# A change to a kernel

A Trainium2 kernel in raw Bass. Each change is traced through the code before it is run; then its result is given, and at the end why.

## The inputs

From the reference program:

~~~python
D_MODEL = 1024
BATCH = 1
SEQ = 256
DEPTH = 2
N_MIXERS = 2
HEAD_DIM = 64
N_HEADS = D_MODEL // HEAD_DIM
MIX_WIDTH = N_HEADS * HEAD_DIM
N_KV_A = max(1, N_HEADS // 8)
N_KV_B = max(1, N_HEADS // 4)
WINDOW = 128
MOBA_BLOCK = 256
MOBA_TOPK = 3
MOBA_Q_CHUNK = 16
ROPE_THETA = 10000.0
NORM_EPS = 1e-5
NEG = -1e30
N_LAYERS_A = (DEPTH + 1) // 2
N_LAYERS_B = DEPTH // 2
IN_A = 2 * MIX_WIDTH + 2 * N_KV_A * HEAD_DIM
IN_B = 2 * MIX_WIDTH + 2 * N_KV_B * HEAD_DIM
N_ATTN_HEADS = 8
N_KV_HEADS = 2
GQA_GROUP = N_ATTN_HEADS // N_KV_HEADS
ATTN_WIDTH = N_ATTN_HEADS * HEAD_DIM
KV_WIDTH = N_KV_HEADS * HEAD_DIM
ROPE_DIM = HEAD_DIM // 4
ROPE_THETA_2 = 500000.0
DILATED_PATTERNS = ((128, 1), (512, 4), (2048, 16))
ATTN_BLOCK = 128
SSM_HEAD_DIM = 64
SSM_HEADS = 16
SSM_INNER = SSM_HEADS * SSM_HEAD_DIM
SSM_GROUPS = 2
D_STATE = 128
CONV_WIDTH = 4
CHUNK = 128
CONV_CH = SSM_INNER + 2 * SSM_GROUPS * D_STATE
MIX_WIDTH_2 = ATTN_WIDTH + SSM_INNER
Q_END = ATTN_WIDTH
def setup_inputs(seed=0):
    out = dict(first_inputs(seed))
    for name, value in second_inputs(seed + 1).items():
        if name != "x":
            out[name + "_2"] = value
    return out
def setup_inputs(seed=0):
    import zlib
    import numpy as np
    out = dict(_drawn_inputs(seed))
    spreads = {}
    factors = {'norm_g': 4.859,
     'conv_b_2': 4.152,
     'ssm_norm_2': 2.849,
     'norm_ffn_2': 3.151,
     'final_norm_2': 2.86}
    for name, (base, spread) in spreads.items():
        noise = np.random.default_rng([zlib.crc32(name.encode()), seed]).standard_normal(out[name].shape)
        drawn = base * np.exp(spread * noise) if base else spread * noise
        out[name] = __import__('jax').numpy.asarray(drawn.astype(out[name].dtype))
    for name, factor in factors.items():
        out[name] = (out[name] * factor).astype(out[name].dtype)
    return out
~~~

## The kernel

This version passes the check below. Parts that the changes do not touch are left out, as marked.

~~~python
import math
from contextlib import ExitStack
import numpy as np
import concourse.bass as bass
from concourse import mybir
F32 = mybir.dt.float32
F32R = mybir.dt.float32r
BF16 = mybir.dt.bfloat16
I32 = mybir.dt.int32
ALU = mybir.AluOpType
ACT = mybir.ActivationFunctionType
AXX = mybir.AxisListType.X
S, D, P = 256, 1024, 128
M = S // P
KD = D // P
HD = 64
NEG = -1e30
BIG = 3e38
EPS = 1e-5
SCALE = HD ** -0.5
FF = 2816
KF = FF // P
# ... lines 23 to 29 left out
RAW, SPLIT = 3, 3
ANGLES_AT = (("rest", 10), ("chunk", 11), ("rest", 11), ("chunk", 12))
SINE_AT, TABLES_AT, ALOG_AT = 13, 21, 18
POOL_SPLITS = 6
POOL_BOTH = (2, 3)
AHEAD = 2
FIRST_ROWS_AT = 4
# ... lines 37 to 42 stand in the diff
QC = 3 * P
C_ID, C_U, C_CT = 0, P, 2 * P
C_COS, C_SIN, C_INV = C_CT + QC, C_CT + QC + 2 * HD, C_CT + QC + 4 * HD
C_KEEP = C_INV + 8
# ... lines 47 to 50 left out
def constants():
# ... lines 52 to 57 left out
    mult = [(d >= 0) * ((d <= 128).astype(np.float32) + (d % 4 == 0) + (d % 16 == 0)) for d in delta]
    for i, x in enumerate(mult):
# ... lines 60 to 72 left out
    for n, per in enumerate(seen):
        for i, x in enumerate(per):
# ... lines 75 to 77 left out
    for part in range(3):
        c[32 * part:32 * part + 32, C_SEL:] = np.eye(32)
    return c
class Step:
    def __init__(self, kind, i, *, loads=None, outs=None, needs=None, first=None, last=None, size=None,
                 buf=None, before=None, src=None, dst=None, k0=None, m=None, n=None, u=None, g=None, j=None,
                 t=None, q=None, bank=None, banks=None, obank=None, block=None, gain=None, added=None,
                 of=None, what=None, rstd=None, att=None, head=None, pair=None, half=None, p=None, pv=None,
                 oev=None, den=None, es=None, z=None, nkv=None, dt=None, kind_of=None, ev=None, rope=None,
# ... lines 87 to 92 stand in the diff
        self.bank, self.banks, self.obank, self.block = bank, banks, obank, block
        self.m, self.n, self.u, self.g, self.j, self.t, self.q, self.mg = m, n, u, g, j, t, q, mg
        self.gain, self.added, self.of, self.what, self.rstd = gain, added, of, what, rstd
        self.att, self.head, self.pair, self.half, self.p, self.pv = att, head, pair, half, p, pv
# ... lines 97 to 100 left out
class Bank:
    def __init__(self, at, before):
        self.at, self.before, self.freed = at, before, None
class Schedule:
    def __init__(self):
        self.steps, self.count, self.blocks, self.banks = [], {}, [], []
        self.parts, self.quarters, self.gains = 0, [], []
        self.soon, self.filled, self.added, self.turned, self.oturned = [], {}, {}, {}, {}
# ... lines 109 to 111 left out
    def step(self, kind, **of):
        s = Step(kind, self.count.get(kind, 0), **of)
        self.count[kind] = s.i + 1
        s.low_later = self.low_later
        self.steps.append(s)
        return s
    def bank(self):
        n = len(self.banks)
        b = Bank(n % NSCR, self.banks[n - NSCR] if n >= NSCR else None)
        assert b.before is None or b.before.freed is not None, "a bank is taken before it is freed"
        self.banks.append(b)
        return b
# ... lines 124 to 134 left out
    def chunk(self, loads, outs, needs, first, last, beside=()):
        order = [(b, wd, ts, m) for b, wd, ts in outs for m in range(M)]
        s = self.step("chunk", loads=loads, outs=order, needs=needs, first=first, last=last,
                      size=sum(x[0] for x in loads))
        self.goes_on(beside)
        assert self.step("rest", of=s).i == s.i
        if last:
            for b, _, _, m in order[:-1]:
                self.parts += 1
                b["ready"][m] = ("part", self.parts)
            order[-1][0]["ready"][M - 1] = ("chunk_tensor", s.i + 1)
        return s
    def two_chunks(self, pair, by_rows, beside, between):
        made = []
        for last, (loads, outs, needs) in enumerate(pair):
            order = [(b, wd, ts, m) for b, wd, ts in outs for m in range(M)]
            if by_rows:
                order = [order[0], order[2], order[1], order[3]]
            made.append(self.step("chunk", loads=loads, outs=order, needs=needs, first=False, last=bool(last),
                                  size=sum(x[0] for x in loads)))
        a, b = made
        a.due, b.due = [(a.i + AHEAD, 0)], [(a.i + AHEAD, 1)]
        for f in beside:
            f()
        self.step("rest", of=a).due = [(b.i + AHEAD, 0)]
        for f in between:
            f()
        self.step("rest", of=b).due = [(b.i + AHEAD, 1)]
        for o, _, _, m in b.outs[:-1]:
            self.parts += 1
# ... lines 165 to 170 stand in the diff
        self.quarters.append(None)
        return s
    def turn(self, src, dst, k0, m):
        b = self.bank()
        s = self.step("turn", src=src, dst=dst, k0=k0, m=m, bank=b)
        b.freed = (s, "vector")
# ... lines 177 to 180 left out
    def gain(self, src):
        if src is not None:
            self.loaded += 1
        g = {"src": src, "i": len(self.gains), "loaded": self.loaded, "users": [], "made": None}
        self.gains.append(g)
        return g
def attention(sc, n):
    a = sc.att
    quads = a["heads"] // 4
    if n:
        next(s for s in reversed(sc.steps) if s.kind in ("chunk", "rest")).low_waits = True
    by_vector, by_scalar = (BY_VECTOR, FLIP_BY_SCALAR) if quads == 4 else (BY_VECTOR_H, FLIP_BY_SCALAR_H)
    if 2 <= n <= quads + 1:
# ... lines 194 to 196 left out
        b.freed = (o, PARTS[o.kind][0])
# ... lines 198 to 209 left out
        sc.last_pv4 = a["pv"][-1]
# ... lines 211 to 221 left out
def add(sc, block, n, m):
    block["evac"][m] = sc.added[n, m] = sc.step("added", n=n, m=m, block=block)
# ... lines 224 to 227 left out
    sc.filled[n, m] = s
def turn_x(sc, n, *ms):
    for m in ms or range(M):
        sc.turned[n, m] = sc.turn(sc.filled[n, m], "x", 4 * n, m)
# ... lines 232 to 234 left out
    b.freed = (s, "vector")
    return s
def first_split(sc, of):
    sc.turned[of.n, of.m] = sc.step("first_split", of=of, n=of.n, m=of.m)
# ... lines 239 to 243 left out
    sc.rstd = sc.step("newton", what=what, before=a)
# ... lines 245 to 260 left out
        sc.rstd = sc.step("newton", what="both", before=a)
# ... lines 262 to 267 left out
def project_chunk(sc, w, cols, ks, block, first, last, beside=(), then=()):
# ... lines 269 to 274 left out
def halves(sc, w, cols, a=(), b=(), c=()):
# ... lines 276 to 279 left out
def out_product(sc, w, kt, beside, mid=False):
    sc.low_later = False
# ... lines 282 to 318 left out
        bk.freed = (s, "scalar")
# ... lines 320 to 324 left out
        bk.freed = (s, "scalar")
# ... lines 326 to 336 left out
        b.freed = (s, "vector")
# ... lines 338 to 340 left out
        sc.oturned[half, s.m] = sc.step("split_o", att=a, half=half, m=s.m, of=s)
# ... lines 342 to 346 left out
        sc.prob_readers, sc.last_pv4 = [None] * 4, None
    return a
def mixer_ab(sc, which, w_in, w_out, nkv, mid=False):
# ... lines 350 to 367 left out
        bk.freed = (s, "scalar")
# ... lines 369 to 371 left out
    sc.low_later = True
# ... lines 373 to 381 left out
        sc.gain_now = sc.gain(None)
# ... lines 383 to 391 left out
def hybrid(sc, layer, w, last_gain):
# ... lines 393 to 401 left out
        bk.freed = (s, "vector")
# ... lines 403 to 407 left out
    def back(j):
        b1, b2 = sc.bank(), sc.bank()
        s = sc.step("xback", j=j, banks=(b1, b2), conv=scan["silu", j + 1], sums=scan["sums"])
        b1.freed = b2.freed = (s, "scalar")
        scan["xback", j] = s
    def bback():
        b1, b2 = sc.bank(), sc.bank()
        s = sc.step("bback", banks=(b1, b2), conv=scan["silu", 0])
        b1.freed = b2.freed = (s, "scalar")
# ... lines 417 to 420 left out
        bk.freed = (scan["sums"], "vector")
# ... lines 422 to 424 left out
        bk.freed = (s, "scalar")
# ... lines 426 to 435 left out
        yb.freed = (y, "vector")
# ... lines 437 to 459 left out
        before = scan.get(f"soft{n - 1}")
        scan[f"soft{n}"] = sc.step(f"soft{n}", layer=layer, ev=ev, before=before)
    sc.low_later = True
# ... lines 463 to 486 left out
        sc.gain_now = sc.gain(("norm_ffn", layer))
# ... lines 488 to 496 left out
        for half in range(2):
# ... lines 498 to 507 left out
    sc.gain_now = sc.gain(last_gain)
    b0, b1 = sc.block(512), sc.block(512)
# ... lines 510 to 513 left out
    for j in range(KF // 2 - 2):
        if j == 1:
            hturn += [sc.turn(x, "h", 2 * x.u, 0) for x in pend]
        sc.chunk(*down(j), j == 0, False)
    ends = [down(KF // 2 - 2), down(KF // 2 - 1)]
    if layer == 0:
        def first_block_ends():
            for m in range(M):
                add(sc, b0, 0, m)
                times_gain(sc, 0, m)
        sc.two_chunks(ends, False, [first_block_ends], [lambda: turn_x(sc, 0, 0)])
        add(sc, b1, 1, 0)
        turn_x(sc, 0, 1)
        times_gain(sc, 1, 0)
        add(sc, b1, 1, 1)
        times_gain(sc, 1, 1)
        norm_goes_on(sc, False)
    else:
        def summed(n, m):
            add(sc, (b0, b1)[n], n, m)
            sc.step("square", n=n, m=m, added=sc.added[n, m])
        def scaled(n, m):
            return sc.step("scaled", n=n, m=m, gain=sc.gain_now)
        def first_rows_end():
            summed(0, 0)
            summed(1, 0)
            scaled(0, 0)
# ... lines 541 to 555 stand in the diff
    sc = Schedule()
    bk = sc.bank()
    s = sc.step("columns", bank=bk)
    bk.freed = (s, "vector")
# ... lines 560 to 576 left out
    sc.gain_now = sc.gain(("norm_g", 1))
# ... lines 578 to 580 left out
    hybrid(sc, 1, w["h"][1], ("final", 0))
    return sc
def due(s):
    if s.kind == "second_weights":
        return [(1, s.i)]
    if s.due is not None:
        return s.due
    if s.i < 2:
        return {("chunk", 0): [], ("rest", 0): [(2, 0)],
                ("chunk", 1): [(2, 1), (3, 0)], ("rest", 1): [(3, 1)]}[s.kind, s.i]
    return [(s.i + AHEAD, 0 if s.kind == "chunk" else 1)]
def half_of(c, half):
    return slice(half * c.size // 2, (half + 1) * c.size // 2)
PARTS = {
    "chunk": ("tensor", "scalar", "vector", "gpsimd"), "columns": ("tensor", "vector"), "first_turn": ("tensor", "vector"), "first_split": ("scalar", "vector"), "gained": ("vector",), "turn": ("tensor", "scalar", "vector"),
    "taps": ("tensor", "scalar"), "mid_gain": ("vector",), "square": ("scalar",), "row_square": ("scalar",), "meansq": ("vector", "gpsimd"), "newton": ("vector",), "added": ("vector",),
# ... lines 597 to 600 left out
    "flip4": ("tensor", "vector"), "scalar_flip4": ("tensor", "scalar"), "pv4": ("tensor",),
    "oev4": ("scalar",), "vector_oev4": ("vector",),  "sink": ("vector", "scalar"), "den": ("vector",), "gate": ("gpsimd",),
    "turn_gate": ("tensor", "vector"), "split_o": ("scalar", "vector"), "pool_rope": ("gpsimd",),
    "soft1": ("vector", "scalar"), "soft2": ("vector", "scalar"), "soft3": ("vector",),
# ... lines 605 to 611 stand in the diff
    def w3(ap):
        return ap.rearrange("(k p) n -> p k n", p=P)
    w = {"in_a": w3(t["w_in_a"][0]), "in_b": w3(t["w_in_b"][0]), "out0": w3(t["w_out"][0]), "out1": w3(t["w_out"][1]),
         "h": [{"in": w3(t["w_in_2"][i]), "out": w3(t["w_out_2"][i]), "gate": w3(t["w_gate_2"][i]),
                "up": w3(t["w_up_2"][i]), "down": w3(t["w_down_2"][i])} for i in range(2)]}
    sc = build_schedule(w)
    chunks = [s for s in sc.steps if s.kind == "chunk"]
# ... lines 619 to 621 left out
    def at(name, shape, dt, where=None):
        size = math.prod(shape[1:]) * (2 if dt == BF16 else 4)
        size = -(-size // 32) * 32
        if where is None:
# ... lines 626 to 629 left out
        return nc.alloc_sbuf_tensor_at(name, shape, dt, offset=where), where + size
    def keep(name, shape, dt=F32):
        return at(name, shape, dt)[0]
    at.end = 0
    h = keep("h", [P, M, D])
    xT = [keep("xT_hi", [P, KD, S], F32R), keep("xT_lo", [P, KD, S], F32R)]
    oT = [keep("oT_hi", [P, 12, S], F32R), keep("oT_lo", [P, 12, S], F32R)]
    warm, _ = at("warm", [P, 512], BF16, place[0] - 2 * 12 * S * 4)
    gain_rows8, _ = at("gain_rows8", [KD, P], F32, place[0] - 2 * 12 * S * 4 + 1024)
    gain_cols, _ = at("gain_cols", [P, KD], F32, place[0] - 2 * 12 * S * 4 + 1536)
    first_x = [at(f"first_x{i}", [P, 512], F32, place[0] - 2 * 12 * S * 4 + 2048 * (i + 1))[0] for i in range(4)]
    raw = [keep(f"raw{i}", [P, CH]) for i in range(RAW)]
    hi = [keep(f"hi{i}", [P, CH], F32R) for i in range(SPLIT)]
    lo = [keep(f"lo{i}", [P, CH], F32R) for i in range(SPLIT)]
    quarter = [keep(f"quarter{i}", [P, 512]) for i in range(2)]
    gains = keep("gains", [P, D])
    cst = keep("cst", [P, C_KEEP])
    masks = keep("masks", [P, 2 * QC + P + 32], BF16)
    csum = keep("csum", [P, P], BF16)
# ... lines 649 to 655 stand in the diff
    power = keep("power", [P, 2])
    posi = keep("posi", [P, M], I32)
    posf = keep("posf", [P, M])
    trig = keep("trig", [P, M, 2, 16])
    sinks = keep("sinks", [P, 2, 16])
    small = keep("small", [P, 2, 3, 16])
    taps = keep("taps", [P, 10 * NCT])
    convw = taps[:, 0:8 * NCT].rearrange("p (l t c) -> p l t c", l=2, t=4)
    convb = taps[:, 8 * NCT:10 * NCT].rearrange("p (l c) -> p l c", l=2)
    shift = keep("shift", [P, 16, M])
    esink = keep("esink", [P, 16, M])
    dens = keep("dens", [P, 8, M])
    totals = keep("totals", [P, 16, M])
# ... lines 669 to 671 left out
    hT = []
    end = base
    for i in range(2):
        x, end = at(f"hT{i}", [P, KF, S], F32R, end)
        hT.append(x)
    sil = []
    for i in range(2):
        x, end = at(f"silu_gate{i}", [P, M, UPW], F32, end)
        sil.append(x)
    scaled, _ = at("scaled", [P, M, D], F32, end)
    result, _ = at("result", [P, M, D], F32, base)
# ... lines 683 to 685 left out
        def put(name, shape, dt=F32, where=None):
# ... lines 687 to 741 left out
    turns, _ = at("trig_stage3", [P, M, 2, 8], F32, e)
    mid_rows = [at(f"mid_row{i}", [P, D], F32, A["q_at"] + 4 * D * i)[0] for i in range(2)]
    assert max(place[0], at.end) <= 229344, (place[0], at.end)
    psum = [nc.alloc_psum_tensor(f"bank{i}", [P, 512], F32) for i in range(8)]
    sem = {}
    for kind, who in PARTS.items():
        for e in who:
            sem[kind, e] = nc.alloc_semaphore(f"{kind}_{e}")
    raw_in = [nc.alloc_semaphore(f"raw_in{i}") for i in range(RAW)]
    part_done = nc.alloc_semaphore("part_done")
# ... lines 752 to 767 left out
    out_done = [nc.alloc_semaphore(f"out_done{m}") for m in range(M)]
    chain = {e: nc.alloc_semaphore(f"chain_{e}") for e in ("vector", "scalar", "gpsimd")}
    links = {"vector": 0, "scalar": 0, "gpsimd": 0}
    def ended(eng, step, who):
        eng.wait_ge(sem[step.kind, who], step.i + 1)
    def freed(eng, bank):
        if bank.before is not None:
            step, who = bank.before.freed
            ended(eng, step, who)
        return psum[4 + bank.at]
    def ready(eng, block, m):
        name, v = block["ready"][m]
        eng.wait_ge(part_done if name == "part" else sem["chunk", "tensor"], v)
# ... lines 781 to 785 left out
    def split_done(eng, i, half):
        if (i, half) in sc.pool_splits:
            eng.wait_ge(sem["chunk", "gpsimd"], sc.pool_splits.index((i, half)) + 1)
        else:
            eng.wait_ge(sem["chunk", "vector"], 2 * i + half + 1 - sum(x < (i, half) for x in sc.pool_splits))
    def split_low(engine, c, half):
        r, cols = c.i % SPLIT, half_of(c, half)
# ... lines 793 to 812 left out
    def _(sp):
        with nc.allow_non_contiguous_dma("small rows and weights by columns"):
            x = t["x"][0].rearrange("(m p) d -> p m d", p=P)
            def first_rows(m):
                sp.dma_start(h[:, m, 0:512], x[:, m, 0:512]).then_inc(x_first[m], 16)
            first_rows(0)
            sp.dma_start(cst[:, 0:P], t["cst"][:, 0:P]).then_inc(const_in, 16)
            def load(c):
# ... lines 821 to 824 left out
                off = 0
# ... lines 826 to 840 left out
                for n, (size, (wt, c0, cw, ks)) in enumerate(c.loads):
# ... lines 842 to 844 left out
                    else:
                        full = c.size // len(ks)
                        dst = slot[:, 0:c.size].rearrange("p (k n) -> p k n", n=full)[:, :, off:off + cw]
                        off += cw
                    sp.dma_start(dst, src).then_inc(raw_in[c.i % RAW], 16)
            def load_small():
                sp.dma_start(posi[:, :], t["positions_2"][0].rearrange("(m p) -> p m", p=P)).then_inc(small_in, 16)
                for n, name in enumerate(("dt_bias_2", "a_log_2", "d_skip_2")):
                    sp.dma_start(small[:, :, n, :], t[name].partition_broadcast(P)).then_inc(small_in, 16)
                sp.dma_start(taps_in[0:8 * NCT, :], t["conv_w_2"].rearrange("l t (c p) -> (l t c) p", p=P))\
                   .then_inc(small_in, 16)
                sp.dma_start(taps_in[8 * NCT:10 * NCT, :], t["conv_b_2"].rearrange("l (c p) -> (l c) p", p=P))\
                   .then_inc(small_in, 16)
            load(chunks[0])
            sp.dma_start(h[:, :, 512:D], x[:, :, 512:D]).then_inc(x_in, 16)
            load(chunks[1])
            load(chunks[2])
            for s in sc.steps:
                if s.kind == "chunk" and s.i + RAW < len(chunks):
                    load(chunks[s.i + RAW])
                if s.kind == "chunk" and s.i == SMALL_AT:
                    load_small()
            for n in range(2):
                sp.wait_ge(sem["result", "scalar"], n + 1)
# ... lines 869 to 875 stand in the diff
        def transpose(out, in_):
            return nc.tensor.transpose(out, in_, ident)
        def warmed(n):
            for _ in range(n):
                nc.tensor.matmul(psum[3][:, :], warm[:, 0:P], warm[:, :], start=True, stop=True)
        pe.wait_ge(warm_up, 1)
        warmed(6)
        for s in sc.steps:
            if s.kind == "columns":
                pe.wait_ge(const_in, 16)
                pe.wait_ge(columns_in, 16)
                nc.tensor.transpose(freed(pe, s.bank)[:, 0:KD], gain_rows8[:, :], cst[0:KD, C_ID:C_ID + KD])\
                  .then_inc(sem["columns", "tensor"], 1)
            if s.kind == "first_turn":
                pe.wait_ge(x_in if s.n else x_first[s.m], 16)
                bank = freed(pe, s.bank)
# ... lines 892 to 899 left out
            if s.kind in ("chunk", "rest"):
                c, half = (s, 0) if s.kind == "chunk" else (s.of, 1)
                for x in c.needs[half]:
                    ended(pe, x, "vector")
                if half == 0 and c.i:
                    split_done(pe, c.i, 0)
                src = {"x": xT, "o": oT, "h": hT}
# ... lines 907 to 912 stand in the diff
                    bank = psum[2 * b["pair"] + m]
                    for i, (name, k, off) in enumerate(ts):
                        if half == 0 and n == 0:
                            if c.i == 0 and i % 2 == 0:
# ... lines 917 to 919 left out
                            elif 2 * i == len(ts):
                                split_done(pe, c.i, 1)
                        still = [x[:, k, m * P:(m + 1) * P] for x in src[name]]
                        for j, (a, mv) in enumerate(((0, hi), (0, lo), (1, hi))):
# ... lines 924 to 930 stand in the diff
                    last.then_inc(sem["chunk", "tensor"], 1)
            elif s.kind == "turn":
                ended(pe, s.src, PARTS[s.src.kind][-1])
                bank = freed(pe, s.bank)
# ... lines 935 to 939 left out
            elif s.kind == "taps":
                pe.wait_ge(small_in, 16 * NSMALL)
                n = 10 * NCT
                nc.tensor.transpose(freed(pe, s.bank)[:, 0:n], taps_in[0:n, :], cst[0:n, C_ID:C_ID + n])\
                  .then_inc(sem["taps", "tensor"], 1)
            elif s.kind == "turn_k":
                B = A if s.rope.kind_of != "h" else Hb
                ended(pe, s.rope, "vector")
                bank = freed(pe, s.bank)
# ... lines 949 to 953 left out
            elif s.kind == "turn_q":
                B = A if s.rope.kind_of != "h" else Hb
                ended(pe, s.rope, PARTS[s.rope.kind][-1])
                bank = freed(pe, s.bank)
# ... lines 958 to 1069 left out
            elif s.kind == "off":
# ... lines 1071 to 1073 left out
                nc.tensor.matmul(bank[:, :], Hb["cross"][:, s.g, :], Hb["xgd"][:, s.g * 512:(s.g + 1) * 512],
                                 start=True, stop=True).then_inc(sem["off", "tensor"], 1)
    @blk.scalar
    def _(act):
        def split(c, half):
# ... lines 1079 to 1082 left out
            if half == 0 and c.i >= SPLIT:
                act.wait_ge(sem["chunk", "tensor"], c.i - SPLIT + 1)
            cols = half_of(c, half)
            nc.scalar.activation(hi[c.i % SPLIT][:, cols], raw[c.i % RAW][:, cols], ACT.Copy)\
              .then_inc(sem["chunk", "scalar"], 1)
        def done(ins, s):
            ins.then_inc(sem[s.kind, "scalar"], 1)
        def piece(k):
            cw = chunks[0].size // 4
            cols = slice(k * cw, (k + 1) * cw)
            act.wait_ge(raw_first[k] if k < 3 else raw_in[0], 16)
            nc.scalar.activation(hi[0][:, cols], raw[0][:, cols], ACT.Copy)\
              .then_inc(sem["chunk", "scalar"] if k % 2 else first_hi, 1)
        def load_masks():
            act.dma_start(sinks[:, 0, :], t["sinks_a"][0].partition_broadcast(P)).then_inc(sinks_in, 16)
            act.dma_start(stage[:, :], t["cst"][:, C_KEEP:C_ALL]).then_inc(masks_in, 16)
        act.dma_start(gain_rows8[:, :], t["norm_g"][0].rearrange("(k p) -> k p", p=P)).then_inc(columns_in, 16)
        junked = []
# ... lines 1101 to 1107 stand in the diff
                if s.kind == "rest" and s.i == 0:
                    act.dma_start(cst[:, P:C_KEEP], t["cst"][:, P:C_KEEP]).then_inc(const_in, 16)
                if s.kind == "rest" and s.i == 1:
                    load_masks()
# ... lines 1112 to 1117 left out
            elif s.kind == "turn":
                act.wait_ge(sem["turn", "tensor"], s.i + 1)
                bank = psum[4 + s.bank.at]
                if s.dst == "h":
                    out = hT[0][:, s.k0:s.k0 + 2, :].rearrange("p k t -> p (k t)")
# ... lines 1123 to 1129 left out
            elif s.kind == "first_split":
                ended(act, s.of, "vector")
                done(nc.scalar.activation(xT[0][:, 4 * s.n:4 * s.n + 4, s.m * P:(s.m + 1) * P],
                                          first_x[s.of.i][:, :].rearrange("p (k t) -> p k t", k=4), ACT.Copy), s)
            elif s.kind == "square":
                if s.added is not None:
# ... lines 1136 to 1141 stand in the diff
                done(nc.scalar.activation(Hb["xs"][:, s.m, :], h[:, s.m, :], ACT.Square,
                                          accum_out=sumsq[:, s.m:s.m + 1]), s)
            elif s.kind == "ev_kv":
                ended(act, s.rstd, "vector")
                bank = ready(act, s.block, s.m)
                B = Hb if s.dt is not None else A
                rs = rms[:, 1, s.m:s.m + 1]
# ... lines 1149 to 1151 left out
                if s.dt is not None:
# ... lines 1153 to 1156 left out
            elif s.kind == "ev_q":
                ended(act, s.rstd, "vector")
                bank = ready(act, s.block, s.m)
                B = Hb if s.kind_of == "h" else A
                done(nc.scalar.activation(B["q"][:, s.m, s.j * 512:(s.j + 1) * 512], bank[:, :], ACT.Copy,
                                          scale=rms[:, 1, s.m:s.m + 1]), s)
            elif s.kind == "ev_z":
                bank = ready(act, s.block, s.m)
                B = Hb if s.kind_of == "h" else A
                done(nc.scalar.activation(B["z"][:, s.m, s.j * 512:(s.j + 1) * 512], bank[:, :], ACT.Silu,
                                          scale=rms[:, 1, s.m:s.m + 1]), s)
            elif s.kind == "ev_x":
                bank = ready(act, s.block, s.m)
                if s.conv is not None:
                    ended(act, s.conv, "tensor")
                done(nc.scalar.activation(Hb["xin"][:, s.m, :], bank[:, :], ACT.Copy,
                                          scale=rms[:, 1, s.m:s.m + 1]), s)
            elif s.kind == "ev_up":
# ... lines 1175 to 1177 left out
                for m in range(M):
                    bank = ready(act, s.block, m)
                    last = nc.scalar.activation(sil[s.i % 2][:, m, :], bank[:, 0:UPW], ACT.Silu,
                                                scale=rms[:, 1, m:m + 1])
                done(last, s)
            elif s.kind == "result":
# ... lines 1184 to 1196 stand in the diff
                done(nc.scalar.activation(taps[:, :], psum[4 + s.bank.at][:, 0:10 * NCT], ACT.Copy), s)
            elif s.kind == "turn_k":
                B = A if s.rope.kind_of != "h" else Hb
                act.wait_ge(sem["turn_k", "tensor"], s.i + 1)
                done(nc.scalar.activation(B["kT"][:, 2 * s.t:2 * s.t + 2, :],
                                          psum[4 + s.bank.at][:, :].rearrange("p (g t) -> p g t", g=2), ACT.Copy), s)
            elif s.kind == "turn_q":
# ... lines 1204 to 1206 left out
                done(nc.scalar.activation(B["qT"][:, c0:c0 + 2, :],
                                          psum[4 + s.bank.at][:, :].rearrange("p (g t) -> p g t", g=2), ACT.Copy), s)
            elif s.kind == "scores":
# ... lines 1210 to 1212 left out
                if s.before is not None:
                    ended(act, s.before, "tensor")
                bank, pr = psum[4 + s.bank.at], B["prob"][:, hd % 4 * QC:hd % 4 * QC + QC]
                nc.scalar.activation(pr[:, 0:P], bank[:, 0:P], ACT.Exp, scale=-1.0, bias=shift[:, hd, 0:1],
                                     accum_out=totals[:, hd, 0:1])
                done(nc.scalar.activation(pr[:, P:QC], bank[:, P:QC], ACT.Exp, scale=-1.0,
                                          bias=shift[:, hd, 1:2], accum_out=totals[:, hd, 1:2]), s)
# ... lines 1220 to 1234 left out
            elif s.kind == "split_o":
                B = Hb if s.att["kind"] == "h" else A
                ended(act, s.of, "vector")
                ks, ms = slice(4 * s.half, 4 * s.half + 4), slice(s.m * P, (s.m + 1) * P)
# ... lines 1239 to 1293 left out
            elif s.kind == "join":
                act.wait_ge(sem["join", "vector"], s.i + 1)
                square_sum(Hb["xs"][:, s.m, s.g * 512:(s.g + 1) * 512], rmy[:, 0, 2 * s.g + s.m:2 * s.g + s.m + 1], s)
    @blk.gpsimd
    def _(pool):
# ... lines 1299 to 1308 left out
        after = {id(sc.gains[g["i"] - 1]["users"][-1]): g for g in sc.gains[1:] if g["src"] is not None}
        for s in sc.steps:
# ... lines 1311 to 1314 left out
            if s.kind in ("chunk", "rest"):
                for i, half in due(s):
                    if (i, half) in sc.pool_splits:
                        pool.wait_ge(sem["chunk", "scalar"], 2 * i + half + 1)
                        split_low(nc.gpsimd, chunks[i], half).then_inc(sem["chunk", "gpsimd"], 1)
# ... lines 1320 to 1323 left out
            if s.kind == "meansq":
                pool.wait_ge(sem["meansq", "vector"], s.i + 1)
                _, ms, rs, _ = norm_parts(s)
                nc.gpsimd.tensor_tensor(rs, ms, power[:, 0:1] if s.what == "out" else power[:, :], ALU.pow).then_inc(sem["meansq", "gpsimd"], 1)
# ... lines 1328 to 1361 left out
            hs, cols = slice(8 * s.j, 8 * s.j + 8), slice(s.j * 512, (s.j + 1) * 512)
# ... lines 1363 to 1374 left out
    def _(dve):
        tt, ts, stt = nc.vector.tensor_tensor, nc.vector.tensor_scalar, nc.vector.scalar_tensor_tensor
        def chained(ins):
            link(dve, "vector", ins)
        def split(c, half):
            dve.wait_ge(sem["chunk", "scalar"], 2 * c.i + half + 1)
            split_low(nc.vector, c, half).then_inc(sem["chunk", "vector"], 1)
        def done(ins, s):
            ins.then_inc(sem[s.kind, "vector"], 1)
        def piece(k):
            cw = chunks[0].size // 4
            cols = slice(k * cw, (k + 1) * cw)
            dve.wait_ge(sem["chunk", "scalar"] if k % 2 else first_hi, k // 2 + 1)
            tt(lo[0][:, cols], raw[0][:, cols], hi[0][:, cols].bitcast(F32), ALU.subtract)\
                .then_inc(sem["chunk", "vector"] if k % 2 else first_lo, 1)
# ... lines 1390 to 1395 left out
        def rotate(B, x, m, n, kind):
            if kind == "h":
                cos = spread(trig[:, m, 0, :].unsqueeze(1), [P, n, 16])
                sin = spread(trig[:, m, 1, :].unsqueeze(1), [P, n, 16])
                x, wd, half = x[:, :, 0:16], 16, 8
            else:
                cos = spread(cst[:, C_COS + m * HD:C_COS + (m + 1) * HD].unsqueeze(1), [P, n, HD])
                sin = spread(cst[:, C_SIN + m * HD:C_SIN + (m + 1) * HD].unsqueeze(1), [P, n, HD])
                wd, half = HD, HD // 2
# ... lines 1405 to 1416 left out
        def angles(part):
# ... lines 1418 to 1436 left out
            else:
                chained(ts(angle[:, :, 0, :], angle[:, :, 0, :], math.pi / 2, None, ALU.add))
                lim = float(np.nextafter(np.float32(math.pi), np.float32(0)))
                ts(angle[:, :, :, :], angle[:, :, :, :], lim, -lim, ALU.min, ALU.max).then_inc(setup_dve, 1)
# ... lines 1441 to 1449 left out
        for s in sc.steps:
# ... lines 1451 to 1483 left out
            elif s.kind == "first_turn":
# ... lines 1485 to 1487 left out
                done(tt(first_x[s.i][:, :].rearrange("p (k t) -> p k t", k=4),
                        psum[4 + s.bank.at][:, :].rearrange("p (k t) -> p k t", k=4),
# ... lines 1490 to 1492 left out
            elif s.kind == "first_split":
                ended(dve, s, "scalar")
                a, b = (x[:, 4 * s.n:4 * s.n + 4, s.m * P:(s.m + 1) * P] for x in xT)
                done(tt(b, first_x[s.of.i][:, :].rearrange("p (k t) -> p k t", k=4), a.bitcast(F32), ALU.subtract), s)
            elif s.kind == "turn":
                dve.wait_ge(sem["turn", "scalar"], s.i + 1)
                bank = psum[4 + s.bank.at]
                if s.dst == "h":
                    a, b = (x[:, s.k0:s.k0 + 2, :].rearrange("p k t -> p (k t)") for x in hT)
                    done(tt(b, bank[:, :], a.bitcast(F32), ALU.subtract), s)
                else:
                    a, b = (x[:, s.k0:s.k0 + 4, s.m * P:(s.m + 1) * P] for x in (xT if s.dst == "x" else oT))
                    done(tt(b, bank[:, :].rearrange("p (k t) -> p k t", k=4), a.bitcast(F32), ALU.subtract), s)
            elif s.kind == "meansq":
                sq, ms, _, _ = norm_parts(s)
                if s.what == "y":
                    dve.wait_ge(sem["join", "scalar"], s.of)
                    done(ts(ms, sq, 1.0 / 512, EPS, ALU.mult, ALU.add), s)
                elif s.what == "both":
                    ended(dve, s.before, "scalar")
# ... lines 1513 to 1522 stand in the diff
                    chained(tt(ms, q[:, :, 0], q[:, :, 1], ALU.add))
# ... lines 1524 to 1530 stand in the diff
                if s.what == "out":
                    chained(stt(y, rs, ms, rs, ALU.mult, ALU.mult))
                else:
                    chained(tt(y, rs, rs, ALU.mult))
                    chained(tt(y, y, ms, ALU.mult))
                chained(ts(y, y, -0.5, 1.5, ALU.mult, ALU.add))
                last = tt(rs, rs, y, ALU.mult)
                if s.what == "both":
                    chained(last)
                    last = tt(rs, rs, rms[:, 2, :], ALU.mult)
                done(last, s)
            elif s.kind == "added":
                bank = ready(dve, s.block, s.m)
                x = h[:, s.m, s.n * 512:(s.n + 1) * 512]
                done(tt(x, bank[:, :], x, ALU.add), s)
            elif s.kind == "ev_up":
                dve.wait_ge(sem["ev_up", "scalar"], s.i + 1)
                if s.before is not None:
                    ended(dve, s.before, "tensor")
                for m in range(M):
                    last = stt(quarter[s.buf][:, m * UPW:(m + 1) * UPW], psum[2 * s.block["pair"] + m][:, UPW:2 * UPW],
                               rms[:, 1, m:m + 1], sil[s.i % 2][:, m, :], ALU.mult, ALU.mult)
# ... lines 1553 to 1574 left out
            elif s.kind == "scores":
# ... lines 1576 to 1578 left out
                added = {"a": masks[:, 0:QC], "b": masks[:, QC:2 * QC], "h": log_mult}[a["kind"]]
# ... lines 1580 to 1615 left out
            elif s.kind == "split_o":
                B = Hb if s.att["kind"] == "h" else A
                ended(dve, s, "scalar")
                ks, ms = slice(4 * s.half, 4 * s.half + 4), slice(s.m * P, (s.m + 1) * P)
# ... lines 1620 to 1682 left out
            elif s.kind == "join":
# ... lines 1684 to 1687 left out
                chained(tt(y, psum[4 + s.bank.at][:, :], y, ALU.add))
                if s.obank is not None:
                    t_ = Hb["rot1"][:, :]
                    chained(tt(t_.rearrange("p (s d) -> p s d", d=HD),
                               psum[4 + s.obank.at][:, :].rearrange("p (s d) -> p s d", d=HD),
                               spread(Hb["ecs"][:, 8 * s.g:8 * s.g + 8].unsqueeze(2), [P, 8, HD]), ALU.mult))
                    chained(tt(y, y, t_, ALU.add))
                ended(dve, s.z, "scalar")
                done(tt(y, y, Hb["z"][:, s.m, c], ALU.mult), s)
            elif s.kind == "ynorm":
                ended(dve, s.rstd, "vector")
                dve.wait_ge(gain_in, 16 * s.gain["loaded"])
                if s.before is not None:
                    ended(dve, s.before, "tensor")
                c = slice(s.g * 512, (s.g + 1) * 512)
                n = 2 * s.g + s.m
                done(stt(quarter[s.buf][:, :], Hb["xs"][:, s.m, c], rmy[:, 2, n:n + 1], gains[:, c],
                         ALU.mult, ALU.mult), s)
            elif s.kind == "final":
                ended(dve, s.rstd, "vector")
                done(stt(h[:, s.m, :], h[:, s.m, :], rms[:, 2, s.m:s.m + 1], mid_rows[0][:, :], ALU.mult, ALU.mult), s)
            elif s.kind == "scaled":
                dve.wait_ge(gain_in, 16 * s.gain["loaded"])
                ended(dve, sc.added[s.n, s.m], "vector")
                c = slice(s.n * 512, (s.n + 1) * 512)
                done(tt(scaled[:, s.m, c], h[:, s.m, c], gains[:, c], ALU.mult), s)
            elif s.kind == "result":
# ... lines 1715 to 1721 stand in the diff
        "w_up_2", "w_down_2", "final_norm_2", "final_g"]
def kernel(**inputs):
    from concourse import bacc
# ... lines 1725 to 1727 left out
    for name in _INS:
        a = np.ascontiguousarray(inputs[name])
        arrays[f"in_{name}"] = a
        t[name] = nc.dram_tensor(f"in_{name}", a.shape, mybir.dt.from_np(a.dtype), kind="ExternalInput").ap()
    c = constants()
    arrays["in_cst"] = c
    t["cst"] = nc.dram_tensor("in_cst", c.shape, F32, kind="ExternalInput").ap()
    t["out"] = nc.dram_tensor("out", (1, S, D), F32, kind="ExternalOutput").ap()
# ... lines 1736 to 1738 left out
~~~

## The check

Each version is built for the chip and then run in the instruction-level simulator with its race detector on. The run must end, and the outputs must be finite and agree with the reference within bounds. A version can fail by a data race, a semaphore race, a deadlock, NaN or inf, wrong values, a read of memory that it has not written, or a refusal by the build. The simulator fills memory that was never written with NaN and refuses most reads of bytes that still belong to an earlier tile.

## Change 1, to the kernel above

~~~diff
--- before.py
+++ after.py
@@ -37,6 +37,8 @@
 SMALL_AT = 6
 CH = 8 * 272
 NSCR = 4
+TAIL = slice(512, 768), slice(768, D)
+ROW_BY_SCALAR = 384
 BY_VECTOR = (2,)
 FLIP_BY_SCALAR = (1, 2, 3, 4)
 BY_VECTOR_H, FLIP_BY_SCALAR_H = (2,), (1, 2)
@@ -87,6 +89,7 @@
                  layer=None, conv=None, soft=None, sums=None, xback=None, bback=None,
                  decay=None, mg=None):
         self.kind, self.i, self.due, self.low_later, self.low_waits = kind, i, None, False, False
+        self.tails, self.closes = (), False
         self.loads, self.outs, self.needs, self.size = loads, outs, needs, size
         self.first, self.last = first, last
         self.buf, self.before, self.src, self.dst, self.k0 = buf, before, src, dst, k0
@@ -165,6 +168,12 @@
             o["ready"][m] = ("part", self.parts)
         o, _, _, m = b.outs[-1]
         o["ready"][m] = ("chunk_tensor", b.i + 1)
+        if by_rows:
+            a.closes, b.tails = True, (self.bank(), self.bank())
+            o["ready"][m] = ("chunk_tensor", a.i + 1)
+            self.parts += 1
+            self.tail_part = self.parts
+        return a, b
     def quarter(self, kind, **of):
         n = len(self.quarters)
         s = self.step(kind, buf=n % 2, before=self.quarters[n - 2] if n >= 2 else None, **of)
@@ -541,15 +550,22 @@
             scaled(1, 0)
             ms.append(sc.step("meansq", what="out", m=0, of=sc.count["square"]))
         ms = []
-        sc.two_chunks(ends, True, [first_rows_end], ())
+        _, ending = sc.two_chunks(ends, True, [first_rows_end], ())
         rs = sc.step("newton", what="out", m=0, before=ms[0])
         sc.step("result", m=0, rstd=rs)
+        add(sc, b1, 1, 1)
+        early = sc.added[1, 1]
         summed(0, 1)
+        part = sc.step("part_sum", of=sc.count["square"])
+        tails = []
+        for q in range(2):
+            tails.append(sc.step("tail_added", q=q, bank=ending.tails[q], of=ending, before=early))
+            sc.step("square", n=1, m=1, q=q, added=tails[q])
+        sc.added[1, 1] = tails[1]
+        part = sc.step("part_sum", of=sc.count["square"] - 1, before=part)
         first = scaled(0, 1)
-        part = sc.step("part_sum", of=sc.count["square"])
-        summed(1, 1)
+        ms.append(sc.step("meansq", what="out", m=1, of=sc.count["square"], before=part))
         second = scaled(1, 1)
-        ms.append(sc.step("meansq", what="out", m=1, of=sc.count["square"], before=part))
         rs = sc.step("newton", what="out", m=1, before=ms[1])
         sc.step("result", m=1, rstd=rs, before=first, added=second)
 def build_schedule(w):
@@ -605,7 +621,7 @@
     "sums": ("tensor", "vector", "scalar"), "conv": ("tensor", "scalar", "vector"), "conv_silu": ("scalar",),
     "bback": ("tensor", "scalar"), "xback": ("tensor", "scalar", "gpsimd"),
     "decay": ("tensor", "scalar", "vector"), "diag": ("tensor",), "off": ("tensor",),
-    "join": ("vector", "scalar"), "ynorm": ("vector",), "final": ("vector",), "scaled": ("vector",), "part_sum": ("vector",),
+    "join": ("vector", "scalar"), "ynorm": ("vector",), "final": ("vector",), "scaled": ("vector",), "part_sum": ("vector",), "tail_added": ("vector",),
     "result": ("vector", "scalar"),
 }
 def build(nc, t):
@@ -649,7 +665,7 @@
     identb = keep("identb", [P, P], BF16)
     ones = keep("ones", [P, P])
     junk = keep("junk", [P, 512], BF16)
-    sumsq = keep("sumsq", [P, 4])
+    sumsq = keep("sumsq", [P, 5])
     rms = keep("rms", [P, 3, M])
     rmy = keep("rmy", [P, 3, 4])
     newt = keep("newt", [P, 3, 2])
@@ -869,7 +885,7 @@
                 c = slice(n * 512, (n + 1) * 512)
                 sp.dma_start(t["out"][0, 0:P, c], result[:, 0, c]).then_inc(out_done[0], 16)
             sp.wait_ge(sem["result", "vector"], 1)
-            sp.dma_start(t["out"][0, P:S, 512:D], result[:, 1, 512:D]).then_inc(out_done[0], 16)
+            sp.dma_start(t["out"][0, P:S, ROW_BY_SCALAR:D], result[:, 1, ROW_BY_SCALAR:D]).then_inc(out_done[0], 16)
             sp.wait_ge(out_done[0], 48)
     @blk.tensor
     def _(pe):
@@ -907,6 +923,18 @@
                 r = c.i % SPLIT
                 per = len(c.outs) // 2
                 for n, (b, wd, ts, m) in enumerate(c.outs[half * per:(half + 1) * per]):
+                    if c.tails and half == 1 and n == per - 1:
+                        for q, tail in enumerate(c.tails):
+                            bank = freed(pe, tail)
+                            for i, (_, k, off) in enumerate(ts):
+                                still = [x[:, k, m * P:(m + 1) * P] for x in hT]
+                                cols = slice(off + q * wd // 2, off + (q + 1) * wd // 2)
+                                for j, (a, mv) in enumerate(((0, hi), (0, lo), (1, hi))):
+                                    last = nc.tensor.matmul(bank[:, 0:wd // 2], still[a], mv[r][:, cols],
+                                                            start=i == 0 and j == 0, stop=i == len(ts) - 1 and j == 2)
+                            if q == 0:
+                                last.then_inc(part_done, 1)
+                        break
                     if c.first and b["before"]:
                         e = b["before"]["evac"][m]
                         ended(pe, e, "vector" if e.kind in ("added", "ev_up") else "scalar")
@@ -924,7 +952,7 @@
                             last = nc.tensor.matmul(
                                 bank[:, 0:wd], still[a], mv[r][:, off:off + wd],
                                 start=c.first and i == 0 and j == 0,
-                                stop=c.last and i == len(ts) - 1 and j == 2)
+                                stop=(c.last or c.closes and half == 1 and n == per - 1) and i == len(ts) - 1 and j == 2)
                     if c.last and (half == 0 or n < per - 1):
                         last.then_inc(part_done, 1)
                 if half:
@@ -1101,7 +1129,7 @@
         def square_sum(x, out, s):
             if junked:
                 ended(act, junked[-1], "scalar")
-            done(nc.scalar.activation(junk[:, :], x, ACT.Square, accum_out=out), s)
+            done(nc.scalar.activation(junk[:, 0:x.shape[-1]], x, ACT.Square, accum_out=out), s)
             junked.append(s)
         for s in sc.steps:
             if s.kind in ("second_weights", "chunk", "rest"):
@@ -1136,6 +1164,9 @@
                     ended(act, s.added, "vector")
                 else:
                     act.wait_ge(x_in if s.n else x_first[s.m], 16)
+                if s.q is not None:
+                    square_sum(h[:, 1, TAIL[s.q]], sumsq[:, 3 + s.q:4 + s.q], s)
+                    continue
                 square_sum(h[:, s.m, s.n * 512:(s.n + 1) * 512], sumsq[:, 2 * s.m + s.n:2 * s.m + s.n + 1], s)
             elif s.kind == "row_square":
                 ended(act, s.added, "vector")
@@ -1184,13 +1215,12 @@
                 ended(act, s.rstd, "vector")
                 if s.before is not None:
                     ended(act, s.before, "vector")
-                for n in range(2 - s.m):
-                    c = slice(n * 512, (n + 1) * 512)
+                for c in (slice(0, ROW_BY_SCALAR),) if s.m else (slice(0, 512), slice(512, D)):
                     done(nc.scalar.activation(result[:, s.m, c], scaled[:, s.m, c], ACT.Copy,
                                               scale=rms[:, 1, s.m:s.m + 1]), s)
                 if s.m:
                     act.wait_ge(sem["result", "scalar"], 3)
-                    act.dma_start(t["out"][0, P:S, 0:512], result[:, 1, 0:512]).then_inc(out_done[1], 16)
+                    act.dma_start(t["out"][0, P:S, 0:ROW_BY_SCALAR], result[:, 1, 0:ROW_BY_SCALAR]).then_inc(out_done[1], 16)
                     act.wait_ge(out_done[1], 16)
             elif s.kind == "taps":
                 act.wait_ge(sem["taps", "tensor"], 1)
@@ -1513,10 +1543,10 @@
                     done(ts(ms, sumsq[:, 0:M], 1.0 / D, EPS, ALU.mult, ALU.add), s)
                 else:
                     dve.wait_ge(sem["square", "scalar"], s.of)
-                    q = sumsq[:, :].rearrange("p (m n) -> p m n", n=2)
+                    q = sumsq[:, 0:4].rearrange("p (m n) -> p m n", n=2)
                     if s.before is not None:
                         ended(dve, s.before, "vector")
-                        done(stt(ms, q[:, 1, 1:2], 1.0 / D, newt[:, 1, 0:1], ALU.mult, ALU.add), s)
+                        done(stt(ms, sumsq[:, 4:5], 1.0 / D, newt[:, 1, 0:1], ALU.mult, ALU.add), s)
                         continue
                     if s.what == "out":
                         q = q[:, s.m:s.m + 1, :]
@@ -1524,7 +1554,20 @@
                     done(ts(ms, ms, 1.0 / D, EPS, ALU.mult, ALU.add), s)
             elif s.kind == "part_sum":
                 dve.wait_ge(sem["square", "scalar"], s.of)
-                done(ts(newt[:, 1, 0:1], sumsq[:, 2:3], 1.0 / D, EPS, ALU.mult, ALU.add), s)
+                if s.before is None:
+                    done(ts(newt[:, 1, 0:1], sumsq[:, 2:3], 1.0 / D, EPS, ALU.mult, ALU.add), s)
+                else:
+                    ended(dve, s.before, "vector")
+                    done(stt(newt[:, 1, 0:1], sumsq[:, 3:4], 1.0 / D, newt[:, 1, 0:1], ALU.mult, ALU.add), s)
+            elif s.kind == "tail_added":
+                if s.q == 0:
+                    dve.wait_ge(part_done, sc.tail_part)
+                else:
+                    dve.wait_ge(sem["chunk", "tensor"], s.of.i + 1)
+                if s.q == 0:
+                    ended(dve, s.before, "vector")
+                x = h[:, 1, TAIL[s.q]]
+                done(tt(x, psum[4 + s.bank.at][:, 0:256], x, ALU.add), s)
             elif s.kind == "newton":
                 ended(dve, s.before, "gpsimd")
                 _, ms, rs, y = norm_parts(s)
@@ -1715,7 +1758,7 @@
                 if s.m:
                     ended(dve, s.added, "vector")
                     ended(dve, s.rstd, "vector")
-                    done(ts(result[:, 1, 512:D], scaled[:, 1, 512:D], rms[:, 1, 1:2], None, ALU.mult), s)
+                    done(ts(result[:, 1, ROW_BY_SCALAR:D], scaled[:, 1, ROW_BY_SCALAR:D], rms[:, 1, 1:2], None, ALU.mult), s)
     program.close()
 _INS = ["x", "norm_g", "w_in_a", "sinks_a", "w_in_b", "w_out", "positions_2", "norm_mix_2", "w_in_2", "conv_w_2",
         "conv_b_2", "dt_bias_2", "a_log_2", "d_skip_2", "ssm_norm_2", "w_out_2", "norm_ffn_2", "w_gate_2",
~~~

### Trace

1. Hunks in order.
- Constants: `TAIL` (512:768, 768:1024) and `ROW_BY_SCALAR = 384`.
- `Step`: fields `tails` and `closes`.
- `two_chunks`: with `by_rows`, chunk a closes, chunk b gets two scratch banks, the last ready becomes `("chunk_tensor", a.i + 1)`, and one more part is numbered.
- `hybrid` end: early `added`, two `part_sum`, two `tail_added`, two quarter-row squares, and a reordered `scaled`.
- `PARTS`: `tail_added` on vector.
- `sumsq`: 4 to 5 columns.
- SP: output slice 384:D.
- PE: tail matmuls and the `stop` rule.
- ACT: `junk` width, square with `q`, result slice and DMA 0:384.
- DVE: `meansq`, `part_sum`, `tail_added`, result 384:D.

2. Order of outs. For the down chunks the code expects four outs. `[order[0], order[2], order[1], order[3]]` gives b0m0, b1m0, b0m1, b1m1, so per = 2. The steps run chunk a, chunk b, `first_rows_end`, rest a, rest b. PE thus runs a half 0, b half 0, a half 1, b half 1.

3. Part counts. Let the count before be p. The loop over `b.outs[:-1]` numbers b0m0 p+1, b1m0 p+2, b0m1 p+3. `self.tail_part` is p+4. On PE, b half 0 increments twice by `if c.last and (half == 0 or n < per - 1)`. In rest b, n = 0 makes the third increment. At n = 1 the tail loop runs, and q = 0 executes `last.then_inc(part_done, 1)`, giving p+4. The `break` skips any further one. The counts agree.

4. Does the chunk semaphore still reach b.i+1? After the `break`, `last` is the final matmul of q = 1, a different instruction from the one carrying `part_done`. `last.then_inc(sem["chunk", "tensor"], 1)` under `if half:` attaches there. The Trainium skill says matmuls complete in program order, so this increment covers both tails. Closed.

5. Is the b1m1 block bank complete when read early? Chunk a half 1, n = 1 is its last contribution, with `stop` true through `c.closes and half == 1 and n == per - 1` at i = last, j = 2. Rest a then raises the chunk semaphore to a.i+1, which the new ready value awaits. Chunk b's n = 1 in half 1 breaks before `bank = psum[2 * b["pair"] + m]`, so PE does not write that bank again. DVE reads it alone; no collision.

6. Values: the old sum was all chunks up to a, plus b's part. Now h gets the former through `added`, then the latter through tails. Tail q covers `off + q * 256` to `off + (q + 1) * 256` of the moving operand with the same three hi/lo products over both k. `start` is true at i = 0, j = 0 and `stop` at the last. Output is [128, 256] fp32, half a bank; 256 columns land at 0:256, which DVE reads. `TAIL[0]` and `TAIL[1]` are the matching columns of h. The sum is the same up to rounding.

7. Operands of the tails: `still` reads hT, whose readiness is awaited at the entry of b's half 0 by `for x in c.needs[half]`. Are both column halves of the hi/lo slot split? In half 0, n = 0, `elif 2 * i == len(ts): split_done(pe, c.i, 1)` fires, and half 0's wait is `split_done(pe, c.i, 0)`. Both came earlier on PE for b. Nothing later overwrites the slot, as b is the last chunk.

8. Scratch banks. `self.bank()` twice gives successive indices, thus distinct banks among 4..7. The assertion needs `banks[n-4].freed`, and turns set it in the schedule. `freed(pe, tail)` waits on that previous reader's step. Those reader steps lie before b, so there is no cycle. The tails' own `freed` stays None; would a later bank assert? No `sc.bank()` call appears after `two_chunks`, and this is the last layer. Block banks are 0..3, so no overlap.

9. DVE order and h. Early `added` writes h[:,1,512:1024]. Tail q = 0 executes `ended(dve, s.before, "vector")` before reading h. Is q = 1 unordered against early? It is later on the same queue, behind the wait already met by q = 0, and its columns 768:1024 do not touch q = 0's. Closed. q = 0 waits p+4, q = 1 waits b.i+1; PE reaches both without anything from this part of DVE. The early wait on a.i+1 precedes p+3 in PE order, so the order of waits is monotone and no deadlock arises.

10. Squares. Let the count after `summed(0, 1)` be s. The first `part_sum` waits s and reads column 2. Tail squares wait `tail_added` 1 and 2 and write `sumsq[:, 3:4]` and `sumsq[:, 4:5]`, raising the count to s+1 and s+2. The second `part_sum` has `of = count - 1 = s+1` and reads column 3. `meansq` has `of = s+2` and reads column 4. Each column is written before its read. `junk[:, 0:256]` matches the 256-wide input, and `ended(act, junked[-1], "scalar")` orders the junk writes. The `continue` skips the second square call; what else stands at the loop end is not visible, but this kind's branch is complete.

11. Accumulation: newt = c2/D + EPS; then `stt(newt, sumsq[:, 3:4], 1/D, newt)` after waiting on `part_sum` 1; then ms = c4/D + newt after waiting on `part_sum` 2. The read-after-write that the Trainium skill's Vector page warns about has a semaphore each time. The total is the full row mean plus EPS. Could newt be in use by newton m = 0? That work is earlier on DVE. The first `part_sum` also waits on a square that waits on `added(0,1)`, issued after newton; the skill calls Vector a strict FIFO. Where `norm_parts` puts its slices is left out, so only the printed order supports this.

12. `sumsq` size: 20 bytes round to 32, as 16 did, so no address moves. The rearrange with n = 2 now takes `0:4`, giving M = 2. The other meansq forms read the same columns.

13. `scaled(1, 1)` looks up `sc.added[1, 1]` at build time, which is `tails[1]`, hence `tail_added` ≥ 2: both tails complete. `scaled(0, 1)` waits on `added(0,1)`. Scaled order stays (0,0), (1,0), (0,1), (1,1), so `before=first` and `added=second` name counts 3 and 4.

14. Result row 1. ACT reads scaled columns 0:384, which lie in the (0,1) piece, after `ended(act, s.before)`. DVE reads 384:1024, crossing into the (0,1) piece; is that awaited? The wait on second, count 4, covers count 3. Writes 0:384 and 384:D are disjoint. ACT's loop makes one increment for m = 1 and two for m = 0, so `wait_ge(..., 3)` is exact. The DMAs cover 0:384 and 384:1024; `out_done[0]` gets 16×3 = 48 and `out_done[1]` 16.

15. The result buffer lies over hT0: row block 1 is bytes 4096..8191, k = 4..7. The tail matmuls read k = 20, 21. Result m = 1 comes after the norm, which needs the tails, so nothing pending is overwritten. For m = 0, bytes 0..4095 are k = 0..3, read by much earlier chunks.

16. Layer 0 calls `two_chunks` with `by_rows` False: `closes` and `tails` stay empty, and its ready value remains b.i+1. The returned pair is ignored.

17. Weighing: no fault followed from the printed lines. The riskiest new access is the early DVE read of the b1m1 bank while PE goes on. It is closed by the wait for a.i+1 together with the `break` that keeps chunk b out of that bank. The remaining doubt is hidden newt slices and unseen users of `square_sum`. The version is expected to pass.

Verdict before the run: it passes the check (chance of passing: 89 in 100).

### Result

The version passed the check. It also gave the right result on a Trainium2 chip.

## Why change 1 passed

A near version deadlocked:

~~~text
DeadlockException: Deadlock detected!
simulate(): machine quiescent with 8 timeline(s) still parked — deadlock:
  Core 0: DVE waits for an instruction of its own.
  Core 0: DVE is stuck at I-9446 (TensorTensor, kernel.py:1569): tail_added_vector (Sem182) is 0 and must be >= 2. DVE I-9446 (TensorTensor, kernel.py:1569) would add 1, but DVE is stuck at it; 1 more instruction would add to it.
  Core 0: ACT is stuck at I-7424 (EventSemaphore, just before kernel.py:1131): tail_added_vector (Sem182) is 0 and must be >= 1. DVE I-9446 (TensorTensor, kernel.py:1569) would add 1, but DVE is stuck at it; 1 more instruction would add to it.
[cut]
~~~

From that version to this one:

~~~diff
--- before.py
+++ after.py
@@ -555,9 +555,10 @@
         sc.step("result", m=0, rstd=rs)
         add(sc, b1, 1, 1)
+        early = sc.added[1, 1]
         summed(0, 1)
         part = sc.step("part_sum", of=sc.count["square"])
         tails = []
         for q in range(2):
-            tails.append(sc.step("tail_added", q=q, bank=ending.tails[q], of=ending))
+            tails.append(sc.step("tail_added", q=q, bank=ending.tails[q], of=ending, before=early))
             sc.step("square", n=1, m=1, q=q, added=tails[q])
         sc.added[1, 1] = tails[1]
@@ -1565,5 +1566,5 @@
                     dve.wait_ge(sem["chunk", "tensor"], s.of.i + 1)
                 if s.q == 0:
-                    ended(dve, sc.added[1, 1], "vector")
+                    ended(dve, s.before, "vector")
                 x = h[:, 1, TAIL[s.q]]
                 done(tt(x, psum[4 + s.bank.at][:, 0:256], x, ALU.add), s)
~~~

The place that could most easily have broken is the wait of the first tail add. The schedule is built whole before any engine's instructions are emitted. `sc.added[1, 1] = tails[1]` runs in that schedule, so a lookup of `sc.added[1, 1]` during emission finds the second tail step, not the earlier block add.

The near version did such a lookup: `ended(dve, sc.added[1, 1], "vector")` at q = 0. `ended` waits for `step.i + 1`. For `tails[1]` that is 2 on `tail_added_vector`, while DVE could post its first increment only after that wait. The message shows this: Sem182 is 0 and must be >= 2, and DVE I-9446 would itself add 1. ACT I-7424 then waits for >= 1, likely the first tail's square.

This version saves `early = sc.added[1, 1]` before the reassignment, passes `before=early`, and waits with `ended(dve, s.before, "vector")`. That names the `added` step, issued earlier on DVE and met by `("chunk_tensor", a.i + 1)`. The deciding rule comes from the code, and the message confirms it.

The later `scaled` step does need `tails[1]`, and its emission lookup of `sc.added[s.n, s.m]` correctly waits for both tails.

The trace in hindsight. The forecast was right. Step 9 decided it, with the order of the early add, q = 0 and q = 1, but it took `s.before` as the early add without asking which step the name holds once the schedule is complete. Step 13 saw that `sc.added[1, 1]` is `tails[1]` and did not join this to the tail wait. Step 17 therefore named the early bank read as riskiest, a sound closure of a different risk.

Recounted: p+4 for the tail part, two tail increments, 48 on `out_done[0]`, k = 4..7 under result row 1. 

Step 11 rested partly on left-out `norm_parts` lines; the simulator pass settles its doubt for the simulator, and the chip gave the right result.

To carry over. When a split of one step into several reassigns a dictionary entry that emission code looks up later, check which step each lookup finds after the whole schedule is built. A wait meant for the earlier step must hold a reference saved before the reassignment.
